# Expert stage: PSUM regrouped to one dot-product bank and three held output groups, with the output and add schedule rebuilt for five streamed groups

A Trainium2 kernel in raw Bass, reviewed for correctness before it was run.

## The reference

~~~python
import jax, jax.numpy as jnp
from jax import lax
import numpy as np
D_MODEL = 1024
BATCH = 1
SEQ = 1024
DEPTH = 1
CHUNK = 64
HEAD_DIM = 64
NORM_EPS = 1e-6
SB_HEADS = 4
SB_BLOCK = 128
SWA_HEADS = 4
SWA_KV_HEADS = 2
SWA_GROUP = SWA_HEADS // SWA_KV_HEADS
SWA_WINDOW = 128
SWA_WINDOW_CHUNKS = SWA_WINDOW // CHUNK
GLA_HEADS = 4
GLA_DK = 64
GLA_DV = 128
GLA_GATE_RANK = 16
GLA_GATE_TAU = 16.0
SB_W = SB_HEADS * HEAD_DIM
SWA_QW = SWA_HEADS * HEAD_DIM
SWA_KVW = SWA_KV_HEADS * HEAD_DIM
GLA_KW = GLA_HEADS * GLA_DK
GLA_VW = GLA_HEADS * GLA_DV
MIX_W = SB_W + SWA_QW + GLA_VW
IN_SPLITS = (SB_W, SB_W, SB_W, SWA_QW, SWA_KVW, SWA_KVW, GLA_KW, GLA_KW, GLA_VW, GLA_VW, GLA_GATE_RANK)
IN_W = sum(IN_SPLITS)
PEER_HEADS = 8
PEER_KEYS = 128
PEER_EXPERTS = PEER_KEYS * PEER_KEYS
PEER_DQ = 256
PEER_TOPK = 16
PEER_TOKEN_BLOCK = 128
kernel_name = "hybrid_sb_swa_gla_peer_trunk"
F32 = jnp.float32
def rms_norm(x, gain):
    xf = x.astype(F32)
    y = xf * lax.rsqrt(jnp.mean(xf * xf, axis=-1, keepdims=True) + NORM_EPS)
    return (y * gain.astype(F32)).astype(x.dtype)
def alibi_slopes(n):
    return jnp.asarray(2.0 ** (-8.0 * np.arange(1, n + 1) / n), dtype=F32)
def stick_breaking_attention(q, k, v):
    B, S, H, d = q.shape
    scale = d ** -0.5
    outs = []
    for i in range(S // SB_BLOCK):
        q0, q1 = i * SB_BLOCK, (i + 1) * SB_BLOCK
        z = jnp.einsum('bthd,bshd->bhts', q[:, q0:q1], k[:, :q1], preferred_element_type=F32) * scale
        t_pos = q0 + jnp.arange(SB_BLOCK)[:, None]
        s_pos = jnp.arange(q1)[None, :]
        mask = s_pos < t_pos
        log_keep = jnp.where(mask, jax.nn.log_sigmoid(-z), 0.0)
        log_surv = lax.cumsum(log_keep, axis=3, reverse=True) - log_keep
        w = jnp.where(mask, jnp.exp(jax.nn.log_sigmoid(z) + log_surv), 0.0)
        outs.append(jnp.einsum('bhts,bshd->bthd', w.astype(v.dtype), v[:, :q1]))
    return jnp.concatenate(outs, axis=1)
def swa_sink_attention(q, k, v, g_q, g_k, sinks):
    B, S, _, d = q.shape
    nC = S // CHUNK
    L = SWA_WINDOW_CHUNKS * CHUNK
    q = rms_norm(q, g_q)
    k = rms_norm(k, g_k)
    qc = q.reshape(B, nC, CHUNK, SWA_KV_HEADS, SWA_GROUP, d)
    def band(x):
        xc = x.reshape(B, nC, CHUNK, SWA_KV_HEADS, d)
        parts = [jnp.pad(xc, ((0, 0), (o, 0), (0, 0), (0, 0), (0, 0)))[:, :nC]
                 for o in range(SWA_WINDOW_CHUNKS - 1, -1, -1)]
        return jnp.concatenate(parts, axis=2)
    kb, vb = band(k), band(v)
    logits = jnp.einsum('bnqhgd,bnkhd->bnhgqk', qc, kb, preferred_element_type=F32) * d ** -0.5
    qi = (SWA_WINDOW_CHUNKS - 1) * CHUNK + jnp.arange(CHUNK)
    kj = jnp.arange(L)
    dist = jnp.abs(qi[:, None] - kj[None, :]).astype(F32)
    slopes = alibi_slopes(SWA_HEADS).reshape(SWA_KV_HEADS, SWA_GROUP)
    bias = -slopes[:, :, None, None] * dist
    key_chunk = jnp.arange(nC)[:, None] - (SWA_WINDOW_CHUNKS - 1) + kj[None, :] // CHUNK
    valid = (key_chunk >= 0)[None, :, None, None, None, :]
    logits = jnp.where(valid, logits + bias, -jnp.inf)
    sink = jnp.broadcast_to(sinks.astype(F32).reshape(SWA_KV_HEADS, SWA_GROUP, 1, 1), logits.shape[:-1] + (1,))
    probs = jax.nn.softmax(jnp.concatenate([logits, sink], axis=-1), axis=-1)[..., :L]
    o = jnp.einsum('bnhgqk,bnkhd->bnqhgd', probs.astype(v.dtype), vb)
    return o.reshape(B, S, SWA_HEADS, d)
def gated_linear_attention(q, k, v, log_a):
    B, S, H, dk = q.shape
    dv = v.shape[-1]
    nC = S // CHUNK
    def chunks(x):
        return x.reshape(B, nC, CHUNK, H, x.shape[-1]).astype(F32)
    qc = chunks(q) * dk ** -0.5
    kc, vc = chunks(k), chunks(v)
    b = jnp.cumsum(chunks(log_a), axis=2)
    b_last = b[:, :, -1:]
    q_dec = qc * jnp.exp(b)
    k_inv = kc * jnp.exp(-b)
    k_end = kc * jnp.exp(b_last - b)
    causal = jnp.tril(jnp.ones((CHUNK, CHUNK), dtype=bool))
    a_intra = jnp.where(causal, jnp.einsum('bnthd,bnshd->bnhts', q_dec, k_inv), 0.0)
    o_intra = jnp.einsum('bnhts,bnshv->bnthv', a_intra, vc)
    chunk_decay = jnp.exp(b_last[:, :, 0])
    chunk_update = jnp.einsum('bnshd,bnshv->bnhdv', k_end, vc)
    def step(state, inp):
        decay, upd = inp
        return state * decay[..., None] + upd, state
    s0 = jnp.zeros((B, H, dk, dv), F32)
    _, s_prev = lax.scan(step, s0, (jnp.moveaxis(chunk_decay, 1, 0), jnp.moveaxis(chunk_update, 1, 0)))
    s_prev = jnp.moveaxis(s_prev, 0, 1)
    o_inter = jnp.einsum('bnthd,bnhdv->bnthv', q_dec, s_prev)
    return (o_intra + o_inter).reshape(B, S, H, dv).astype(v.dtype)
def hybrid_mixer(h, w_in, g_q, g_k, sinks, w_gla_a, b_gla_a, g_out, w_out):
    B, S, _ = h.shape
    proj = h @ w_in
    offsets = np.cumsum(IN_SPLITS)[:-1].tolist()
    (sb_q, sb_k, sb_v, swa_q, swa_k, swa_v,
     gla_q, gla_k, gla_v, gla_g, gla_lr) = jnp.split(proj, offsets, axis=-1)
    def heads(x, n):
        return x.reshape(B, S, n, -1)
    o_sb = stick_breaking_attention(heads(sb_q, SB_HEADS), heads(sb_k, SB_HEADS), heads(sb_v, SB_HEADS))
    o_swa = swa_sink_attention(heads(swa_q, SWA_HEADS), heads(swa_k, SWA_KV_HEADS),
                               heads(swa_v, SWA_KV_HEADS), g_q, g_k, sinks)
    log_a = jax.nn.log_sigmoid((gla_lr @ w_gla_a + b_gla_a).astype(F32)) / GLA_GATE_TAU
    o_gla = gated_linear_attention(heads(gla_q, GLA_HEADS), heads(gla_k, GLA_HEADS),
                                   heads(gla_v, GLA_HEADS), heads(log_a, GLA_HEADS))
    g_sb, g_swa, g_gla = jnp.split(g_out, [SB_W, SB_W + SWA_QW])
    o_sb = rms_norm(o_sb, g_sb.reshape(SB_HEADS, HEAD_DIM)).reshape(B, S, SB_W)
    o_swa = rms_norm(o_swa, g_swa.reshape(SWA_HEADS, HEAD_DIM)).reshape(B, S, SWA_QW)
    o_gla = rms_norm(o_gla, g_gla.reshape(GLA_HEADS, GLA_DV)).reshape(B, S, GLA_VW) * jax.nn.silu(gla_g)
    return jnp.concatenate([o_sb, o_swa, o_gla], axis=-1) @ w_out
def peer_block(hb, w_q, keys, u, v):
    T = hb.shape[0]
    K = PEER_TOPK
    q = (hb @ w_q).reshape(T, PEER_HEADS, 2, PEER_DQ // 2)
    s = jnp.einsum('thpd,pkd->thpk', q, keys, preferred_element_type=F32)
    top_s, top_i = lax.top_k(s, K)
    cand_s = (top_s[:, :, 0, :, None] + top_s[:, :, 1, None, :]).reshape(T, PEER_HEADS, K * K)
    cand_i = (top_i[:, :, 0, :, None] * PEER_KEYS + top_i[:, :, 1, None, :]).reshape(T, PEER_HEADS, K * K)
    best_s, pos = lax.top_k(cand_s, K)
    idx = jnp.take_along_axis(cand_i, pos, axis=-1)
    g = jax.nn.softmax(best_s, axis=-1)
    act = jax.nn.gelu(jnp.einsum('thkd,td->thk', u[idx], hb, preferred_element_type=F32), approximate=False)
    return jnp.einsum('thk,thkd->td', (g * act).astype(v.dtype), v[idx])
def peer_ffn(h, w_q, keys, u, v):
    B, S, D = h.shape
    hf = h.reshape(-1, PEER_TOKEN_BLOCK, D)
    y = lax.map(lambda hb: peer_block(hb, w_q, keys, u, v), hf)
    return y.reshape(B, S, D)
def setup_inputs(seed: int = 0) -> dict:
    key = jax.random.key(seed)
    ks = jax.random.split(key, 20)
    n = jax.random.normal
    L, D = DEPTH, D_MODEL
    return {
        "x": n(ks[0], (BATCH, SEQ, D), F32),
        "c": n(ks[1], (BATCH, D), F32),
        "w_ada": n(ks[2], (L, D, 6 * D), F32) * (0.3 * D ** -0.5),
        "b_ada": n(ks[3], (L, 6 * D), F32) * 0.01,
        "g_norm_mix": 1.0 + 0.02 * n(ks[4], (L, D), F32),
        "w_in": n(ks[5], (L, D, IN_W), F32) * D ** -0.5,
        "g_q": 1.0 + 0.02 * n(ks[6], (L, HEAD_DIM), F32),
        "g_k": 1.0 + 0.02 * n(ks[7], (L, HEAD_DIM), F32),
        "sinks": 0.5 * n(ks[8], (L, SWA_HEADS), F32),
        "w_gla_a": n(ks[9], (L, GLA_GATE_RANK, GLA_KW), F32) * GLA_GATE_RANK ** -0.5,
        "b_gla_a": 0.01 * n(ks[10], (L, GLA_KW), F32),
        "g_mix_out": 1.0 + 0.02 * n(ks[11], (L, MIX_W), F32),
        "w_out": n(ks[12], (L, MIX_W, D), F32) * MIX_W ** -0.5,
        "g_norm_ffn": 1.0 + 0.02 * n(ks[13], (L, D), F32),
        "w_peer_q": n(ks[14], (L, D, PEER_HEADS * PEER_DQ), F32) * D ** -0.5,
        "peer_keys": n(ks[15], (L, 2, PEER_KEYS, PEER_DQ // 2), F32) * (PEER_DQ // 2) ** -0.5,
        "peer_u": n(ks[16], (L, PEER_EXPERTS, D), F32) * D ** -0.5,
        "peer_v": n(ks[17], (L, PEER_EXPERTS, D), F32),
    }
def reference(x, c, w_ada, b_ada, g_norm_mix, w_in, g_q, g_k, sinks, w_gla_a, b_gla_a,
              g_mix_out, w_out, g_norm_ffn, w_peer_q, peer_keys, peer_u, peer_v):
    c_act = jax.nn.silu(c)
    for l in range(DEPTH):
        mod = (c_act @ w_ada[l] + b_ada[l])[:, None, :]
        shift1, scale1, gate1, shift2, scale2, gate2 = jnp.split(mod, 6, axis=-1)
        h = rms_norm(x, g_norm_mix[l]) * (1.0 + scale1) + shift1
        x = x + gate1 * hybrid_mixer(h, w_in[l], g_q[l], g_k[l], sinks[l], w_gla_a[l], b_gla_a[l],
                                     g_mix_out[l], w_out[l])
        h = rms_norm(x, g_norm_ffn[l]) * (1.0 + scale2) + shift2
        x = x + gate2 * peer_ffn(h, w_peer_q[l], peer_keys[l], peer_u[l], peer_v[l])
    return x
_drawn_inputs = setup_inputs
def setup_inputs(seed=0):
    import zlib
    import numpy as np
    out = dict(_drawn_inputs(seed))
    spreads = {}
    factors = {'b_ada': 3.414,
     'g_norm_mix': 6.988,
     'g_q': 8.0,
     'g_k': 8.0,
     'sinks': 8.0,
     'w_gla_a': 3.623,
     'b_gla_a': 64.0,
     'g_mix_out': 21.594,
     'g_norm_ffn': 26.198}
    for name, (base, spread) in spreads.items():
        noise = np.random.default_rng([zlib.crc32(name.encode()), seed]).standard_normal(out[name].shape)
        drawn = base * np.exp(spread * noise) if base else spread * noise
        out[name] = __import__('jax').numpy.asarray(drawn.astype(out[name].dtype))
    for name, factor in factors.items():
        out[name] = (out[name] * factor).astype(out[name].dtype)
    return out
~~~

## The kernel before

This version passed the check below.

Parts that the change does not touch are left out, as marked.

~~~python
from contextlib import ExitStack
import numpy as np
import concourse.bass as bass
from concourse import mybir
F32 = mybir.dt.float32
F32R = mybir.dt.float32r
U32 = mybir.dt.uint32
ALU = mybir.AluOpType
ACT = mybir.ActivationFunctionType
AX = mybir.AxisListType
LINE = 512
P = 128
T = 1024
NT = T // P
D = 1024
KD = D // P
HALF = 512
EPS = 1e-6
HD = 64
H = 4
DV = 128
CHUNK = 64
NC = T // CHUNK
RANK = 16
TAU = 16.0
PH = 8
KEYS = 128
TOPK = 16
NEG = -1.0e30
SOFT_LINEAR = 30.0
NFM = 8
TMW = 256
NTM = 7
TM_SBV, TM_SWQ, TM_SWK, TM_SWV, TM_GV, TM_GG = 0, 256, 512, 640, 768, 1280
QKG = 6
SWA_ORDER = (0, 2, 1, 3)
NA = 4
NB_TILES = NT - NA
TA = NA * P
TBD = NB_TILES * P
PICKS = P * NA
# ... lines 42 to 48 left out
TAKEN = []
# ... lines 50 to 53 left out
EXP_AND_LN = 6
# ... lines 55 to 58 left out
def allocators(nc, ctx):
    def sb(name, shape, dt=F32):
        return ctx.enter_context(nc.sbuf_tensor(name, shape, dt, align_bytes=LINE if dt is F32R else 32))
    def ps(name, shape, dt=F32):
        return ctx.enter_context(nc.psum_tensor(name, shape, dt))
    def sem(name):
        TAKEN.append(nc.alloc_semaphore(name))
        return TAKEN[-1]
    return sb, ps, sem
class Norm:
# ... lines 69 to 101 left out
    def split_high(self, act, n):
        act.wait_ge(self.full_ready, n + 1)
        self.nc.scalar.activation(self.columns(self.hi, n), self.full[:, n % 2], ACT.Copy).then_inc(self.hi_ready, 1)
    def prepare(self, dve):
        self.nc.vector.memset(self.eps[:], EPS).then_inc(self.eps_ready, 1)
# ... lines 107 to 153 left out
def adaln_and_norm(nc, k, d, constants, hi, lo):
    with ExitStack() as ctx:
        sb, ps, sem = allocators(nc, ctx)
        norm = Norm(nc, ctx, k, d["x"], 0, (hi,), (lo,), "n1_")
        HJ = KD // 2
        BUF = 4
# ... lines 160 to 252 left out
def project_in(nc, k, d, hi, lo, fm, tm, wide_row):
    with ExitStack() as ctx:
# ... lines 255 to 259 left out
        HJ = KD // 2
        BUFS = 4
        late = [(m, h) for m in (2, 5, 4, 3) for h in range(2)]
        LAST = len(late) * KD
# ... lines 264 to 271 left out
        ADD_AT, LOG_AT, SCAN_AT, EXP_AT, SCALE_AT = 3, 5, 9, 10, 11
# ... lines 273 to 290 left out
        def evacuate(eng, n, who):
# ... lines 292 to 295 left out
            if kind == "fm":
                nc.scalar.activation(fm[:, j], out[:, n % 2, 0:T], ACT.Copy).then_inc(evacuated, 1)
            elif kind == "lr":
                nc.scalar.activation(lr, tiles(out[0:RANK, n % 2, 0:T]), ACT.Copy).then_inc(evacuated, 1)
            else:
                if j == 0:
# ... lines 302 to 304 left out
        with nc.Block(no_gpsimd_drain=True) as block:
# ... lines 306 to 328 left out
            def _(act):
# ... lines 330 to 342 left out
                for n, (kind, j, wide) in enumerate(jobs):
# ... lines 344 to 346 left out
                    nc.scalar.activation(whi[:, n % 2, 0:KD * wide], raw[:, n % 2, 0:KD * wide],
                                         ACT.Copy).then_inc(hi_ready, 1)
                    if n >= 1:
                        evacuate(act, n - 1, 0)
# ... lines 351 to 359 left out
            def _(dve):
# ... lines 361 to 412 left out
                for n, (kind, j, wide) in enumerate(jobs):
# ... lines 414 to 416 left out
                    nc.vector.tensor_tensor(wlo[:, 0:KD * wide], raw[:, n % 2, 0:KD * wide],
                                            whi[:, n % 2, 0:KD * wide].bitcast(F32), ALU.subtract).then_inc(lo_ready, 1)
                    if n >= 1:
                        evacuate(dve, n - 1, 1)
# ... lines 421 to 492 left out
def stick_breaking(nc, k, d, fm, tm, o, w_out):
    units = [(h, j) for h in range(H) for j in range(NT - 1, -1, -1)]
    REST = slice(H * HD, D)
    SQRT_AT = NT + 1
    SCALE_AT = SQRT_AT + 3
    assert SCALE_AT + 2 * NT <= len(units)
    DEPTH = 3
# ... lines 500 to 502 left out
    with ExitStack() as ctx:
# ... lines 504 to 521 left out
        with nc.Block(no_gpsimd_drain=True) as block:
# ... lines 523 to 680 left out
            def _(act):
# ... lines 682 to 688 left out
                load_exp_and_ln(nc)
                nc.scalar.activation(fm[:, 0:2], fm[:, 0:2], ACT.Copy, scale=float(HD) ** -0.5).then_inc(q_scaled, 1)
                log1p(0)
                log1p(1)
# ... lines 693 to 710 left out
def sliding_window(nc, k, d, tm, o):
    W2 = 2 * P
    with ExitStack() as ctx:
# ... lines 714 to 740 left out
        with nc.Block(no_gpsimd_drain=True) as block:
# ... lines 742 to 756 left out
            def _(act):
                for j in range(3):
                    act.wait_ge(qk_turned, j + 1)
                    src = (raw if j != 1 else turned)[:].rearrange("p a b -> p (a b)")
                    nc.scalar.activation(qk[:, j], src, ACT.Copy).then_inc(qk_ready, 1)
                nc.scalar.activation(sig[:], tm[:, :, TM_GG:TM_GG + H * DV], ACT.Sigmoid).then_inc(sig_ready, 1)
                for m in range(NT):
# ... lines 764 to 773 left out
                    first = 0 if m else H
                    nc.scalar.activation(pt[:, m % 2, first:], turned[:, first:], ACT.Copy).then_inc(pt_ready, 1)
            @block.vector
            def _(dve):
# ... lines 778 to 854 left out
def gated_linear(nc, k, d, fm, tm, decays, o):
    with ExitStack() as ctx:
# ... lines 857 to 881 left out
        with nc.Block() as block:
# ... lines 883 to 953 left out
            def _(act):
                for g in range(2):
                    act.wait_ge(kt_ready, g + 1)
                    nc.scalar.activation(kend[:, :, g * P:(g + 1) * P], big[:, g].rearrange("p (t c) -> p t c", t=NT),
                                         ACT.Copy).then_inc(k_ready, 1)
                act.wait_ge(ssq_ready, NT)
                nc.scalar.activation(ssq[:], ssq[:], ACT.Sqrt, bias=eps[:, 0:1], scale=1.0 / HD).then_inc(std_ready, 1)
                for m in range(NT):
                    act.wait_ge(out_ready, m + 1)
                    nc.scalar.activation(o[:, m, 512:T].rearrange("p (g r c) -> p r g c", g=2, r=2), out, ACT.Copy).then_inc(out_taken, 1)
            @block.vector
            def _(dve):
# ... lines 966 to 1002 left out
def split_in_place(nc, ctx, name, shape, side="left"):
    start = -(-nc.sbuf_base // LINE) * LINE
    raw = ctx.enter_context(nc.sbuf_tensor(name, shape, F32, side=side, align_bytes=LINE))
# ... lines 1006 to 1013 left out
def project_out_and_norm(nc, k, d, o, w_out, x1, his, los, load_ahead):
    with ExitStack() as ctx:
        sb, ps, sem = allocators(nc, ctx)
        SLOTS = 3
        PIECES = 4
        KQ = KD // PIECES
# ... lines 1020 to 1031 left out
        turned_ready, hi_ready, lo_ready, whi_ready, wlo_ready, y_ready, gated_ready, x1_ready, stored, \
            ssq_ready, std_ready, rstd_ready, normed, turned2_ready, full_ready, hi2_ready, lo2_ready, eps_ready \
            = map(sem, ("po_turned_ready", "po_hi_ready", "po_lo_ready", "po_whi_ready", "po_wlo_ready", "po_y_ready",
# ... lines 1035 to 1046 left out
        with nc.Block(no_gpsimd_drain=True) as block:
# ... lines 1048 to 1071 left out
            def _(act):
                def split_w(s, q):
                    if q == 0:
                        act.wait_ge(w_out.arrived[s], 16)
                    at = slice(q * KQ, (q + 1) * KQ)
                    nc.scalar.activation(whi[:, s, at], raw[s][:, at], ACT.Copy).then_inc(whi_ready, 1)
                def split_high(t):
                    act.wait_ge(turned_ready, t + 1)
                    if t >= 2:
                        act.wait_ge(y_ready, ends[t - 2] + 1)
                    nc.scalar.activation(hi[:, t % 2], turned[:, t % 2], ACT.Copy).then_inc(hi_ready, 1)
                def deviation(t):
                    act.wait_ge(x1_ready, ends[t] + 1)
# ... lines 1085 to 1088 left out
                def modulated_high(t):
                    act.wait_ge(full_ready, t + 1)
                    nc.scalar.activation(columns(his, t), blocks(t), ACT.Copy).then_inc(hi2_ready, 1)
                split_w(0, 0)
                split_high(0)
# ... lines 1094 to 1110 left out
            def _(dve):
                def split_w(s, q):
                    dve.wait_ge(whi_ready, PIECES * s + q + 1)
                    at = slice(q * KQ, (q + 1) * KQ)
                    nc.vector.tensor_tensor(wlo[s][:, at], raw[s][:, at], whi[:, s, at].bitcast(F32),
                                            ALU.subtract).then_inc(wlo_ready, 1)
                def split_low(t):
                    dve.wait_ge(hi_ready, t + 1)
                    if t >= 2:
                        dve.wait_ge(y_ready, ends[t - 2] + 1)
                    nc.vector.tensor_tensor(lo[:, t % 2], turned[:, t % 2], hi[:, t % 2].bitcast(F32),
                                            ALU.subtract).then_inc(lo_ready, 1)
                def residual(n):
                    s, t = units[n]
                    at = slice(s * HALF, (s + 1) * HALF)
                    dve.wait_ge(y_ready, n + 1)
                    nc.vector.tensor_tensor(o[:, t, at], y[:, n % 2], k.gate1[:, at], ALU.mult).then_inc(gated_ready, 1)
                    dve.wait_ge(gated_ready, n + 1)
# ... lines 1129 to 1162 left out
            def _(pe):
# ... lines 1164 to 1178 left out
                for n, (s, t) in enumerate(units):
# ... lines 1180 to 1183 left out
                    for kk in range(KD):
                        if t == 0 and kk % KQ == 0:
                            pe.wait_ge(wlo_ready, PIECES * s + kk // KQ + 1)
                        for a, b in ((hi, whi[:, s]), (hi, wlo[s]), (lo, whi[:, s])):
                            mm = nc.tensor.matmul(y[:, n % 2], a[:, t % 2, kk], b[:, kk],
                                                  start=kk == 0 and a is hi and b is not wlo[s],
                                                  stop=kk == KD - 1 and a is lo)
                    mm.then_inc(y_ready, 1)
                    if s == 0:
                        if t + 2 < NT:
# ... lines 1194 to 1198 left out
PER_HEAD = 6
PER_STEP = 18
STEPS = 4
AFTER_HEADS = 8
ROUTED = PH * PER_HEAD + AFTER_HEADS
assert ROUTED + STEPS * PER_STEP == KEYS
class Ahead:
# ... lines 1206 to 1222 left out
    def load_and_store(self, sp, n, c, more):
        if more:
            sp.wait_ge(self.ulo_ready, n + 1)
            self.load(sp, n + 2, c)
        sp.wait_ge(self.gelu_ready, n + 1)
        at = n + self.base
        dst = self.acts[at] if isinstance(n, int) else self.acts[bass.ds(at, 1)].rearrange("a i t -> (a i) t")
# ... lines 1230 to 1233 left out
    def split_high(self, act, n, c, turn, first):
        act.wait_ge(self.u_in[c], 16 * turn + 16)
        if not first:
            act.wait_ge(self.dots_ready, n - 1)
        self.nc.scalar.activation(self.uhi[:, c], self.u[:, c], ACT.Copy).then_inc(self.uhi_ready, 1)
    def split_low(self, eng, n, c, first):
        eng.wait_ge(self.uhi_ready, n + 1)
        if not first:
            eng.wait_ge(self.dots_ready, n - 1)
        eng.tensor_tensor(self.ulo[:, c], self.u[:, c], self.uhi[:, c].bitcast(F32),
                          ALU.subtract).then_inc(self.ulo_ready, 1)
    def dots(self, pe, n, c, first):
        pe.wait_ge(self.uhi_ready, n + 1)
        if not first:
            pe.wait_ge(self.gelu_ready, n - 1)
        for kk in range(KD):
            for b in (self.hi, self.lo):
# ... lines 1251 to 1257 left out
    def gelu(self, act, n, c, turn, first):
        act.wait_ge(self.dots_ready, n + 1)
        if not first:
            act.wait_ge(self.stored[c], 16 * turn)
        self.nc.scalar.activation(self.out[:, c], self.ps[:, c], ACT.Gelu).then_inc(self.gelu_ready, 1)
class ExpertInputs:
    def __init__(self, nc, ctx, d):
        sem = allocators(nc, ctx)[2]
        def sb(name, shape, dt=F32):
            return ctx.enter_context(nc.sbuf_tensor(name, shape, dt, side="right", align_bytes=LINE if dt is F32R else 32))
# ... lines 1268 to 1283 left out
    def high_u(self, act, c, turn):
        act.wait_ge(self.u_in[c], 16 * turn + 16)
        self.nc.scalar.activation(self.uhi[:, c], self.u[:, c], ACT.Copy).then_inc(self.uhi_ready, 1)
    def low_u(self, dve, n, c):
        dve.wait_ge(self.uhi_ready, n + 1)
# ... lines 1289 to 1295 left out
class RouteInputs:
    def __init__(self, nc, ctx, d):
# ... lines 1298 to 1300 left out
        self.w_in, self.const_in = nc.alloc_semaphore("ro_w_in"), nc.alloc_semaphore("ro_const_in")
# ... lines 1302 to 1305 left out
def route(nc, k, d, hi, lo, first_T, second_T, gate_T, sparse, acts, inputs, stream):
    ROWS = 3
    SHORT = 4
    WIDE = ROWS * TOPK
    CAND = WIDE + (TOPK - ROWS) * SHORT
    assert all((a + 1) * (b + 1) > TOPK for a in range(ROWS, TOPK) for b in range(SHORT, TOPK))
    LOWEST = -3.0e38
    with ExitStack() as ctx:
# ... lines 1314 to 1346 left out
        LINKS = 26
        with nc.Block(no_gpsimd_drain=True) as block:
# ... lines 1349 to 1386 left out
            def _(pe):
# ... lines 1388 to 1400 left out
                def scores(h, p, first):
# ... lines 1402 to 1407 left out
                    mm.then_inc(s_ready, 1)
                def dots(h, pair, first):
                    for c in range(2):
                        ahead.dots(pe, PER_HEAD * h + 2 * pair + c, c, first and pair == 0)
# ... lines 1412 to 1438 left out
            def _(act):
                def split(h, p):
                    act.wait_ge(w_in, 16 * h + 16)
                    nc.scalar.activation(whi[:, p], raw[:, p], ACT.Copy).then_inc(hi_ready, 1)
                def head(h, first, last):
                    def queries(p):
                        act.wait_ge(q_ready, 2 * h + p + 1)
                        if not first:
                            act.wait_ge(s_ready, 2 * h + p - 1)
                        nc.scalar.activation(qT[:, p], q_ps[:], ACT.Copy).then_inc(qT_ready, 1)
                    def scores(p):
                        act.wait_ge(s_ready, 2 * h + p + 1)
                        if not first:
                            act.wait_ge(score_used, h)
                        nc.scalar.activation(score[:, p], s_ps[:], ACT.Copy).then_inc(score_ready, 1)
                    def chunks(pair):
                        for c in range(2):
# ... lines 1456 to 1488 left out
                for n, dst in enumerate((first_T, second_T, gate_T)):
                    src = (q_ps[:], s_ps[:].rearrange("p t c -> p (t c)"), q_ps[:])[n]
                    act.wait_ge(turned_ready, n + 1)
                    nc.scalar.activation(dst[:], src[:, 0:TBD], ACT.Copy).then_inc(copied, 1)
            @block.vector
            def _(dve):
                def gates(h, count, signal=None):
# ... lines 1496 to 1500 left out
                    nc.vector.tensor_tensor(gate[:, :, bass.ds(h * TOPK, TOPK)], shifted[:],
                                            inverse[:].unsqueeze(2).to_broadcast([P, NT, TOPK]),
                                            ALU.mult).then_inc(signal or vec, 1)
                def head(h, first):
                    base = 0 if first else h * LINKS - 3
# ... lines 1506 to 1575 left out
TB = 64
NB = TBD // TB
TG = 8
def gate_matrix(nc, d, hi, lo, first_T, second_T, gate_T, scratch, acts, stream):
    with ExitStack() as ctx:
# ... lines 1581 to 1590 left out
        GPB = TB // TG
        GPI = 2 * GPB
        assert STEPS == NB // 2
        COUNT = STEPS * PER_STEP
# ... lines 1595 to 1600 left out
        with nc.Block(no_gpsimd_drain=True) as block:
# ... lines 1602 to 1619 left out
            def _(pool):
                def block_pair(step, first):
                    for g in range(GPI):
                        for c in lows_at(g):
                            ahead.split_low(pool, PER_STEP * step + c, c % 2, first and c < 2)
                block_pair(0, True)
                with pool.Fori(1, STEPS) as step:
                    block_pair(step, False)
            @block.tensor
            def _(pe):
                def block_pair(step, first):
                    for g in range(GPI):
                        pe.wait_ge(a_hot_ready, GPI * step + g + 1)
                        pe.wait_ge(b_gated, GPI * step + g + 1)
                        if not first or g >= 2:
                            pe.wait_ge(placed, GPI * step + g - 1)
                        for t in range(TG):
# ... lines 1637 to 1639 left out
                        for n in chunks_at(g):
                            ahead.dots(pe, PER_STEP * step + n, n % 2, first and n < 2)
                block_pair(0, True)
                with pe.Fori(1, STEPS) as step:
                    block_pair(step, False)
            @block.scalar
            def _(act):
                for c in range(2):
                    ahead.split_high(act, c, c, 0, True)
                def block_pair(step, first, last):
                    for g in range(GPI):
                        b = g // GPB
                        act.wait_ge(prod_ready, GPI * step + g + 1)
                        if not first and g % GPB == 0:
                            act.wait_ge(stored[b], 16 * step)
                        at = slice(g % GPB * TG, (g % GPB + 1) * TG)
                        nc.scalar.activation(out[:, b, :, at].rearrange("p j t -> p t j"), prod[:, g % 2],
                                             ACT.Copy).then_inc(placed, 1)
                        if g % GPB == GPB - 1:
                            act.wait_ge(placed, GPI * step + g + 1)
# ... lines 1660 to 1662 left out
                        for n in chunks_at(g):
                            turn = PER_STEP // 2 * step + n // 2
                            ahead.gelu(act, PER_STEP * step + n, n % 2, turn, first and n < 2)
                            if not last or n < PER_STEP - 2:
                                ahead.split_high(act, PER_STEP * step + n + 2, n % 2, turn + 1, False)
                block_pair(0, True, False)
# ... lines 1669 to 1674 left out
            def _(dve):
                dve.wait_ge(iota_in, 16)
                numbers = iota[:].unsqueeze(1).to_broadcast([P, TG, P])
                def block_pair(step, first):
                    for g in range(GPI):
                        at = bass.ds(2 * TB * step + TG * g, TG)
                        def spread(a):
                            return a.unsqueeze(2).to_broadcast([P, TG, P])
                        if not first or g >= 2:
                            dve.wait_ge(prod_ready, GPI * step + g - 1)
                        for t in range(TG):
                            token = bass.ds(2 * TB * step + TG * g + t, 1)
                            last = nc.vector.tensor_scalar(b_hot[:, g % 2, t], iota[:], second_T[:, token],
                                                           gate_T[:, token], ALU.is_equal, ALU.mult)
                        last.then_inc(b_gated, 1)
                        nc.vector.tensor_tensor(a_hot[:, g % 2], numbers, spread(first_T[:, at]),
                                                ALU.is_equal).then_inc(a_hot_ready, 1)
                block_pair(0, True)
                with dve.Fori(1, STEPS) as step:
                    block_pair(step, False)
                dve.wait_ge(ahead.dots_ready, COUNT - 1)
                stream.low_u(dve, 0, 0)
RING = 8
def experts(nc, k, d, hi, lo, total, scratch, acts, sparse, x1, result, stream):
    CH = KEYS
    ST = CH // 2
    NY = 2 * NB_TILES
    HELD = NY // 4
    ADDED = NY - HELD
    PER = PICKS // ST
    assert PER == RING
    with ExitStack() as ctx:
        sb, ps, sem = allocators(nc, ctx)
        u, uhi, ulo, v = stream.u, stream.uhi, stream.ulo, stream.v
        vhi = sb("ex_vhi", [P, 2, 2, D], F32R)
        vlo = sb("ex_vlo", [P, 2, 2, D], F32R)
        g = sb("ex_g", [P, 2, TBD])
        whi = sb("ex_whi", [P, 2, 2, TBD], F32R)
        wlo = sb("ex_wlo", [P, 2, 2, TBD], F32R)
        ring = sb("ex_ring", [P, RING, D])
        pick = sb("ex_pick", [P, P, NA])
        present = sb("ex_present", [P, 2, PER])
        dots = ps("ex_dots", [P, 2, TBD])
        held = ps("ex_held", [P, HELD, HALF])
        y = ps("ex_y", [P, 2, HALF])
        prod = ps("ex_prod", [P, 2, HALF])
        g_in, pick_in = ([sem(f"ex_{n}_in{c}") for c in range(2)] for n in ("g", "pick"))
        u_in, v_in, uhi_ready, ulo_ready = stream.u_in, stream.v_in, stream.uhi_ready, stream.ulo_ready
        row_in = [sem(f"ex_row_in{i}") for i in range(RING)]
        x1_in = [sem(f"ex_x1_in{i}") for i in range(RING)]
        gated, result_ready, stored, cleared = map(sem, ("ex_gated", "ex_result_ready", "ex_stored", "ex_cleared"))
        vhi_ready, vlo_ready, dots_ready, gelu_ready, weighted, whi_ready, wlo_ready, \
            y_ready, y_added, held_ready, pick_weighted, row_added, prod_ready = map(sem, (
                "ex_vhi_ready", "ex_vlo_ready", "ex_dots_ready",
                "ex_gelu_ready", "ex_weighted", "ex_whi_ready", "ex_wlo_ready", "ex_y_ready", "ex_y_added",
                "ex_held_ready", "ex_pick_weighted", "ex_row_added", "ex_prod_ready"))
        rows = d["peer_v"].rearrange("a i d -> (a i) d")
        places = acts[:].rearrange("a i t -> (a i t)").unsqueeze(1)
# ... lines 1733 to 1742 left out
        with nc.Block(no_gpsimd_drain=True) as block:
            @block.sync
            def _(sp):
# ... lines 1746 to 1757 left out
                def stage(s, b, first, last):
                    for c in range(2):
                        n = 2 * s + c
                        if not last or n + 2 < CH:
                            sp.wait_ge(weighted, n + 1)
                            load_g(n + 2, c)
                        if not last:
                            sp.wait_ge(ulo_ready, n + 3)
                            stream.load_u(sp, n + 4, c)
                        if not last or n + 2 < CH:
                            sp.wait_ge(vlo_ready, n + 1)
                            stream.load_v(sp, n + 2, c)
# ... lines 1770 to 1794 left out
                    element(1, PER + i)
                for s in range(ST):
                    for i in range(RING):
                        if s + 1 < ST:
                            pool.wait_ge(prod_ready, 2 * (RING * s + i + 1))
                            row(s + 1, i)
                        if s + 2 < ST:
                            if i == 0:
                                pool.wait_ge(pick_weighted, s + 1)
                            element(s + 2, PER * (s + 2) + i)
            @block.tensor
            def _(pe):
                def dot_products(n, c, first):
                    pe.wait_ge(uhi_ready, n + 1)
                    if not first:
                        pe.wait_ge(wlo_ready, n - 1)
                    for kk in range(KD):
                        for b in (hi, lo):
                            nc.tensor.matmul(dots[:, c], uhi[:, c, kk], b[:, kk], start=kk == 0 and b is hi, stop=False)
                    pe.wait_ge(ulo_ready, n + 1)
                    for kk in range(KD):
                        mm = nc.tensor.matmul(dots[:, c], ulo[:, c, kk], hi[:, kk], start=False, stop=kk == KD - 1)
                    mm.then_inc(dots_ready, 1)
                def product(dst, b, n, opens, closes):
                    t, half = n // 2, n % 2
                    for c in range(2):
                        for w, x in ((whi, vhi), (whi, vlo), (wlo, vhi)):
                            mm = nc.tensor.matmul(dst, w[:, b, c, t * P:(t + 1) * P],
                                                  x[:, b, c, half * HALF:(half + 1) * HALF],
                                                  start=opens and c == 0 and w is whi and x is vhi,
                                                  stop=closes and c == 1 and w is wlo)
                    return mm
                def outputs(s, b, part, opens, closes):
                    pe.wait_ge(wlo_ready, 2 * s + 2)
                    pe.wait_ge(vlo_ready, 2 * s + 2)
                    for n in range(3 * part, 3 * part + 3):
                        if n == 3 * part + 2:
                            product(held[:, part], b, part, opens, closes).then_inc(held_ready, 1)
                            pe.wait_ge(y_added, ADDED * s + n - 1)
                        elif not opens or n >= 2:
                            pe.wait_ge(y_added, ADDED * s + n - 1)
                        product(y[:, n % 2], b, HELD + n, True, True).then_inc(y_ready, 1)
                def stage(s, b, first, last):
                    for c in range(2):
                        dot_products(2 * s + c, c, first and b == 0)
                        if not first or b:
                            outputs(s - 1, 1 - b, c, first, False)
                run(pe, stage)
                for part in range(2):
                    outputs(ST - 1, 1, part, False, True)
            @block.scalar
            def _(act):
                def split_u(n, c, turn):
                    act.wait_ge(dots_ready, n - 1)
                    stream.high_u(act, c, turn)
                def multiply(s, b, j, first):
                    i, h = j // 2, j % 2
                    act.wait_ge(row_in[i], 16 * s + 16)
                    act.wait_ge(pick_weighted, s + 1)
                    if not first or j >= 2:
                        act.wait_ge(row_added, 2 * PER * s + j - 1)
                    nc.scalar.activation(prod[:, h], ring[:, i, h * HALF:(h + 1) * HALF], ACT.Copy,
                                         scale=present[:, b, i:i + 1]).then_inc(prod_ready, 1)
                stream.high_u(act, 1, 0)
                stream.stores_done(act)
                def stage(s, b, first, last):
                    opening = first and b == 0
                    def products(c, a, z):
                        if not opening:
                            for j in range(PER * c + a, PER * c + z):
                                multiply(s - 1, 1 - b, j, first)
                    for c in range(2):
                        n = 2 * s + c
                        act.wait_ge(dots_ready, n + 1)
                        nc.scalar.activation(dots[:, c], dots[:, c], ACT.Gelu).then_inc(gelu_ready, 1)
                        products(c, 0, 1)
                        act.wait_ge(weighted, n + 1)
                        nc.scalar.activation(whi[:, b, c], dots[:, c], ACT.Copy).then_inc(whi_ready, 1)
                        products(c, 1, 2)
                        if not last or n + 2 < CH:
                            split_u(n + 2, c, s + 1)
                        products(c, 2, 4)
                        act.wait_ge(v_in[c], 16 * s + 16)
                        if not first:
                            act.wait_ge(y_ready, ADDED * s - ADDED)
                        nc.scalar.activation(vhi[:, b, c], v[:, c], ACT.Copy).then_inc(vhi_ready, 1)
                        products(c, 4, 8)
                run(act, stage)
                for j in range(2 * PER):
                    multiply(ST - 1, 1, j, False)
            @block.vector
            def _(dve):
                def low_part(dst, high, full):
                    return nc.vector.scalar_tensor_tensor(dst, high.bitcast(F32), -1.0, full, ALU.mult, ALU.add)
                def low_u(n, c):
                    dve.wait_ge(dots_ready, n - 1)
                    stream.low_u(dve, n, c)
                def add(s, b, n, first):
                    dst = total[:, NA + (HELD + n) // 2, n % 2 * HALF:(n % 2 + 1) * HALF]
                    dve.wait_ge(y_ready, ADDED * s + n + 1)
                    if first:
                        nc.vector.tensor_copy(dst, y[:, n % 2]).then_inc(y_added, 1)
                    else:
                        nc.vector.tensor_tensor(dst, dst, y[:, n % 2], ALU.add).then_inc(y_added, 1)
                def carried(s, b, first):
                    if not first:
                        add(s - 2, b, ADDED - 1, False)
                    elif b:
                        nc.vector.memset(total[:, NT - 1, HALF:], 0.0).then_inc(cleared, 1)
                        dve.wait_ge(cleared, 1)
                def low_v(s, b, c):
                    dve.wait_ge(vhi_ready, 2 * s + c + 1)
                    for at in (slice(0, HALF), slice(HALF, D)):
                        last = low_part(vlo[:, b, c, at], vhi[:, b, c, at], v[:, c, at])
                    last.then_inc(vlo_ready, 1)
                def weigh(s, c):
                    dve.wait_ge(g_in[c], 16 * s + 16)
                    dve.wait_ge(gelu_ready, 2 * s + c + 1)
                    nc.vector.scalar_tensor_tensor(dots[:, c], g[:, c], 1.0, dots[:, c], ALU.mult, ALU.mult).then_inc(weighted, 1)
                def low_weights(s, b, c):
                    dve.wait_ge(whi_ready, 2 * s + c + 1)
                    low_part(wlo[:, b, c], whi[:, b, c], dots[:, c]).then_inc(wlo_ready, 1)
                def weigh_picks(s, b, turn):
                    at = bass.ds(PER * s, PER)
                    dve.wait_ge(pick_in[b], 16 * PER * turn + 16 * PER)
                    nc.vector.tensor_tensor(present[:, b], weights[:, at], gates[:, at], ALU.mult).then_inc(pick_weighted, 1)
                def add_row(s, j, first):
                    t, h = j // 2 % NA, j % 2
                    at = slice(h * HALF, (h + 1) * HALF)
                    dve.wait_ge(prod_ready, 2 * PER * s + j + 1)
                    if first and j < 2 * NA:
                        nc.vector.tensor_copy(total[:, t, at], prod[:, h]).then_inc(row_added, 1)
                    else:
                        dve.wait_ge(row_added, 2 * PER * s + j - 2 * NA + 1)
                        nc.vector.tensor_tensor(total[:, t, at], total[:, t, at], prod[:, h], ALU.add).then_inc(row_added, 1)
                stream.low_u(dve, 1, 1)
                def stage(s, b, first, last):
                    opening = first and b == 0
                    if not opening:
                        weigh_picks(s - 1, 1 - b, s // 2 - 1 + b)
                    def rows(c, a, z):
                        if not opening:
                            for j in range(PER * c + a, PER * c + z):
                                add_row(s - 1, j, first)
                    def sums(n):
                        if not opening:
                            add(s - 1, 1 - b, n, first)
                    for c in range(2):
                        n = 2 * s + c
                        if c:
                            sums(2)
                        else:
                            carried(s, b, first)
                        weigh(s, c)
                        rows(c, 0, 1)
                        low_weights(s, b, c)
                        rows(c, 1, 2)
                        sums(3 * c)
                        if not last or n + 2 < CH:
                            low_u(n + 2, c)
                        rows(c, 2, 4)
                        sums(3 * c + 1)
                        rows(c, 4, 5)
                        if not first:
                            dve.wait_ge(y_ready, ADDED * s - ADDED)
                        low_v(s, b, c)
                        rows(c, 5, 8)
                run(dve, stage)
                def finish(t):
                    if 0 <= 2 * (t - NA) < HELD:
                        for half in range(2):
                            at, group = slice(half * HALF, (half + 1) * HALF), 2 * (t - NA) + half
                            source = held[:, group] if group < HELD else total[:, t, at]
                            last = nc.vector.tensor_tensor(total[:, t, at], source, k.gate2[:, at], ALU.mult)
                    else:
                        last = nc.vector.tensor_tensor(total[:, t], total[:, t], k.gate2[:], ALU.mult)
                    last.then_inc(gated, 1)
# ... lines 1972 to 1975 left out
                for j in range(2 * PER):
                    add_row(ST - 1, j, False)
                    if j == 0:
                        carried(ST, 0, False)
                    if j % 2 and j // 2 < ADDED:
                        add(ST - 1, 1, j // 2, False)
                dve.wait_ge(row_added, 2 * PICKS)
                for t in range(NT):
                    if t == NA:
                        dve.wait_ge(held_ready, HELD * ST)
                        dve.wait_ge(y_added, ADDED * ST)
                    finish(t)
class Kept:
    pass
class Sparse:
    def __init__(self, nc, ctx):
        def sb(name, shape, dt=F32):
            return ctx.enter_context(nc.sbuf_tensor(name, shape, dt, side="right"))
# ... lines 1994 to 1997 left out
def trunk(nc, d, out):
    TAKEN.clear()
    x1 = nc.dram_tensor("x1_scratch", [T, D], F32)
    gates = nc.dram_tensor("gate_scratch", [NB, P, KEYS, TB], F32)
    acts = nc.dram_tensor("act_scratch", [KEYS, P, TA], F32)
    with ExitStack() as ctx:
# ... lines 2004 to 2008 left out
        with ExitStack() as mix:
            def sbm(name, shape, dt=F32):
                return mix.enter_context(nc.sbuf_tensor(name, shape, dt, side="right"))
# ... lines 2012 to 2015 left out
            with ExitStack() as parts:
# ... lines 2017 to 2019 left out
                with ExitStack() as normed:
                    hi, lo = (normed.enter_context(nc.sbuf_tensor(n, [P, KD, T], F32R, side="right", align_bytes=LINE))
# ... lines 2022 to 2032 left out
                stick_breaking(nc, k, d, fm, tm, o, w_out)
            hi_b, lo_b = sb("h2_hi_b", [P, KD, TBD], F32R), sb("h2_lo_b", [P, KD, TBD], F32R)
            picks = ctx.enter_context(ExitStack())
            sbp = allocators(nc, picks)[0]
# ... lines 2037 to 2044 left out
        first_T, second_T, gate_T = (picked.enter_context(nc.sbuf_tensor(n, [P, TBD], F32, side="right"))
# ... lines 2046 to 2099 left out
def kernel(**inputs):
# ... lines 2101 to 2104 left out
    for name, a in _layout(inputs).items():
        arrays[name + "_dram"] = a = np.ascontiguousarray(a)
        d[name] = nc.dram_tensor(name + "_dram", a.shape, mybir.dt.from_np(a.dtype), kind="ExternalInput").ap()
    out = nc.dram_tensor("out_dram", (T, D), F32, kind="ExternalOutput").ap()
# ... lines 2109 to 2112 left out
~~~

## The change

The expert stage splits eight PSUM banks between dot products, output groups held in PSUM for the whole loop, output groups streamed through `y` and summed in SBUF, and `prod`. The change shrinks `dots` to one bank and spends the freed bank on a third held group, so the vector engine makes five adds per stage instead of six. The tensor engine now waits for the previous low weights before it reuses `dots`. The `y` bank is chosen by `(n + b) % 2` because five is odd, and `weigh` moves ahead of the adds so that the single dots bank turns round sooner.

~~~diff
--- before.py
+++ after.py
@@ -1698,9 +1698,9 @@
 def experts(nc, k, d, hi, lo, total, scratch, acts, sparse, x1, result, stream):
     CH = KEYS
     ST = CH // 2
     NY = 2 * NB_TILES
-    HELD = NY // 4
+    HELD = 3
     ADDED = NY - HELD
     PER = PICKS // ST
     assert PER == RING
     with ExitStack() as ctx:
@@ -1713,9 +1713,9 @@
         wlo = sb("ex_wlo", [P, 2, 2, TBD], F32R)
         ring = sb("ex_ring", [P, RING, D])
         pick = sb("ex_pick", [P, P, NA])
         present = sb("ex_present", [P, 2, PER])
-        dots = ps("ex_dots", [P, 2, TBD])
+        dots = ps("ex_dots", [P, TBD])
         held = ps("ex_held", [P, HELD, HALF])
         y = ps("ex_y", [P, 2, HALF])
         prod = ps("ex_prod", [P, 2, HALF])
         g_in, pick_in = ([sem(f"ex_{n}_in{c}") for c in range(2)] for n in ("g", "pick"))
@@ -1806,15 +1806,15 @@
             def _(pe):
                 def dot_products(n, c, first):
                     pe.wait_ge(uhi_ready, n + 1)
                     if not first:
-                        pe.wait_ge(wlo_ready, n - 1)
+                        pe.wait_ge(wlo_ready, n)
                     for kk in range(KD):
                         for b in (hi, lo):
-                            nc.tensor.matmul(dots[:, c], uhi[:, c, kk], b[:, kk], start=kk == 0 and b is hi, stop=False)
+                            nc.tensor.matmul(dots[:], uhi[:, c, kk], b[:, kk], start=kk == 0 and b is hi, stop=False)
                     pe.wait_ge(ulo_ready, n + 1)
                     for kk in range(KD):
-                        mm = nc.tensor.matmul(dots[:, c], ulo[:, c, kk], hi[:, kk], start=False, stop=kk == KD - 1)
+                        mm = nc.tensor.matmul(dots[:], ulo[:, c, kk], hi[:, kk], start=False, stop=kk == KD - 1)
                     mm.then_inc(dots_ready, 1)
                 def product(dst, b, n, opens, closes):
                     t, half = n // 2, n % 2
                     for c in range(2):
@@ -1826,18 +1826,17 @@
                     return mm
                 def outputs(s, b, part, opens, closes):
                     pe.wait_ge(wlo_ready, 2 * s + 2)
                     pe.wait_ge(vlo_ready, 2 * s + 2)
-                    for n in range(3 * part, 3 * part + 3):
-                        if n == 3 * part + 2:
-                            product(held[:, part], b, part, opens, closes).then_inc(held_ready, 1)
+                    for n in (range(2, 5) if part else range(2)):
+                        if not opens or n >= 2:
                             pe.wait_ge(y_added, ADDED * s + n - 1)
-                        elif not opens or n >= 2:
-                            pe.wait_ge(y_added, ADDED * s + n - 1)
-                        product(y[:, n % 2], b, HELD + n, True, True).then_inc(y_ready, 1)
+                        product(y[:, (n + b) % 2], b, HELD + n, True, True).then_inc(y_ready, 1)
+                        if n < HELD:
+                            product(held[:, n], b, n, opens, closes).then_inc(held_ready, 1)
                 def stage(s, b, first, last):
                     for c in range(2):
-                        dot_products(2 * s + c, c, first and b == 0)
+                        dot_products(2 * s + c, c, first and b == 0 and c == 0)
                         if not first or b:
                             outputs(s - 1, 1 - b, c, first, False)
                 run(pe, stage)
                 for part in range(2):
@@ -1865,12 +1864,12 @@
                                 multiply(s - 1, 1 - b, j, first)
                     for c in range(2):
                         n = 2 * s + c
                         act.wait_ge(dots_ready, n + 1)
-                        nc.scalar.activation(dots[:, c], dots[:, c], ACT.Gelu).then_inc(gelu_ready, 1)
+                        nc.scalar.activation(dots[:], dots[:], ACT.Gelu).then_inc(gelu_ready, 1)
                         products(c, 0, 1)
                         act.wait_ge(weighted, n + 1)
-                        nc.scalar.activation(whi[:, b, c], dots[:, c], ACT.Copy).then_inc(whi_ready, 1)
+                        nc.scalar.activation(whi[:, b, c], dots[:], ACT.Copy).then_inc(whi_ready, 1)
                         products(c, 1, 2)
                         if not last or n + 2 < CH:
                             split_u(n + 2, c, s + 1)
                         products(c, 2, 4)
@@ -1892,11 +1891,11 @@
                 def add(s, b, n, first):
                     dst = total[:, NA + (HELD + n) // 2, n % 2 * HALF:(n % 2 + 1) * HALF]
                     dve.wait_ge(y_ready, ADDED * s + n + 1)
                     if first:
-                        nc.vector.tensor_copy(dst, y[:, n % 2]).then_inc(y_added, 1)
+                        nc.vector.tensor_copy(dst, y[:, (n + b) % 2]).then_inc(y_added, 1)
                     else:
-                        nc.vector.tensor_tensor(dst, dst, y[:, n % 2], ALU.add).then_inc(y_added, 1)
+                        nc.vector.tensor_tensor(dst, dst, y[:, (n + b) % 2], ALU.add).then_inc(y_added, 1)
                 def carried(s, b, first):
                     if not first:
                         add(s - 2, b, ADDED - 1, False)
                     elif b:
@@ -1909,12 +1908,12 @@
                     last.then_inc(vlo_ready, 1)
                 def weigh(s, c):
                     dve.wait_ge(g_in[c], 16 * s + 16)
                     dve.wait_ge(gelu_ready, 2 * s + c + 1)
-                    nc.vector.scalar_tensor_tensor(dots[:, c], g[:, c], 1.0, dots[:, c], ALU.mult, ALU.mult).then_inc(weighted, 1)
+                    nc.vector.scalar_tensor_tensor(dots[:], g[:, c], 1.0, dots[:], ALU.mult, ALU.mult).then_inc(weighted, 1)
                 def low_weights(s, b, c):
                     dve.wait_ge(whi_ready, 2 * s + c + 1)
-                    low_part(wlo[:, b, c], whi[:, b, c], dots[:, c]).then_inc(wlo_ready, 1)
+                    low_part(wlo[:, b, c], whi[:, b, c], dots[:]).then_inc(wlo_ready, 1)
                 def weigh_picks(s, b, turn):
                     at = bass.ds(PER * s, PER)
                     dve.wait_ge(pick_in[b], 16 * PER * turn + 16 * PER)
                     nc.vector.tensor_tensor(present[:, b], weights[:, at], gates[:, at], ALU.mult).then_inc(pick_weighted, 1)
@@ -1940,21 +1939,22 @@
                         if not opening:
                             add(s - 1, 1 - b, n, first)
                     for c in range(2):
                         n = 2 * s + c
+                        weigh(s, c)
                         if c:
-                            sums(2)
+                            sums(1)
                         else:
                             carried(s, b, first)
-                        weigh(s, c)
                         rows(c, 0, 1)
                         low_weights(s, b, c)
                         rows(c, 1, 2)
-                        sums(3 * c)
+                        sums(2 * c)
                         if not last or n + 2 < CH:
                             low_u(n + 2, c)
                         rows(c, 2, 4)
-                        sums(3 * c + 1)
+                        if c:
+                            sums(3)
                         rows(c, 4, 5)
                         if not first:
                             dve.wait_ge(y_ready, ADDED * s - ADDED)
                         low_v(s, b, c)
~~~

## The check

The check is the build for the chip, then a run in the instruction-level simulator with its race detector on. The run must end, and the outputs must be finite and agree with the reference within bounds. The ways it can end:

A. it passes
B. a data race: two accesses to the same memory (SBUF, PSUM or DRAM) that nothing orders, a PSUM bank conflict among them
C. a semaphore race: a wait that different increments can meet, or an increment or clear that is not ordered with a wait and can change what the wait sees
D. deadlock or hang: instructions wait on each other for ever, whether the build finds the cycle, the simulator stops, or the run times out
E. NaN or inf turns up in an output or on the way
F. wrong values: finite, but they differ from the reference by more than the check allows
G. a read of memory that was never written or still holds another tile's data, or an access out of bounds
H. the build refuses the kernel: no space, an operand or instruction that the hardware rules do not allow, or a check of the builder such as low-precision accumulation
I. the chip stops the program with an error

## The review, before the run

**PSUM space.** `dots` takes 1 bank, `held` 3, `y` 2 and `prod` 2, which is 8 of 8. Each matmul output is 512 fp32, one bank, as the Trainium skill's PSUM page requires. The held groups keep separate banks, so one group's `start` cannot clear another's bits. Safe.

**Single `dots` bank.** The order is PE, ACT Gelu, DVE `weigh`, ACT copy to `whi`, DVE `low_weights`. The last reader signals `wlo_ready`. PE waits `pe.wait_ge(wlo_ready, n)` before dot product n, so n-1 is fully consumed. Only n = 0 skips the wait. Safe.

**`y` banks.** Product number q = 5s+n writes bank q % 2. This equals `(n + b) % 2`, since b is the parity of s at every call: `add(s - 1, 1 - b, n, first)`, `add(s - 2, b, ADDED - 1, False)`, and the tail with (62, 0) and (63, 1). PE waits for `y_added` >= q-1, so add q-2 is done. Safe.

**Counts.** Each stage adds n = 0, 1, 2, 3 through `sums`, and n = 4 through `carried` one stage later. The tail adds (62, 4) and then (63, 0..4). `y_added` ends at 320 = `ADDED * ST`, and `held_ready` ends at 192 = `HELD * ST`.

**Deadlock.**
- Part 0, n = 1 needs `y_added` >= 5(s-1), the carried add. That add follows `weigh(s, 0)`, which needs dot 2s, issued earlier on PE.
- Dot 2s+1 needs `low_weights(s, 0)`, which does not wait on part 0.
- Part 1, n = 4 needs add 2, which DVE issues after `low_weights(s, 1)`.
- The ACT products need `row_added` values from earlier rows.

No cycle found.

**Reuse of `vhi`, `vlo`, `whi`, `wlo`.** `y_ready` >= 5(s-1) means product n = 4 of stage s-2 is done. It is the last matmul of that stage, after held group 2. `whi` and `wlo` are covered by `dots_ready`, since dot 2s follows `outputs(s-2, 1)` on PE. Safe.

**Destinations in `total`: least trust.** PE computes streamed group HELD+n, and `product` places it with `t, half = n // 2, n % 2` on that group number. The add uses `dst = total[:, NA + (HELD + n) // 2, n % 2 * HALF:(n % 2 + 1) * HALF]`. The tile comes from HELD+n but the half comes from n alone. With HELD = 2 the parities agreed. With HELD = 3 they are opposite:

| n | group | computed for | added into |
|---|---|---|---|
| 0 | 3 | tile 5, half 1 | tile 5, half 0 |
| 1 | 4 | tile 6, half 0 | tile 6, half 1 |
| 2 | 5 | tile 6, half 1 | tile 6, half 0 |
| 3 | 6 | tile 7, half 0 | tile 7, half 1 |
| 4 | 7 | tile 7, half 1 | tile 7, half 0 |

Tiles 6 and 7 therefore have their column halves exchanged. In `finish(5)`, group 2 writes `held[:, 2]` times `gate2` over half 0, which discards group 3. Group 3 then reads `total[:, 5, HALF:]`, which nothing in the expert stage wrote.

The clear is misaligned as well. `nc.vector.memset(total[:, NT - 1, HALF:], 0.0)` zeroes tile 7 half 1, but the carried group n = 4 accumulates into half 0. Its first add, at stage 2, reads bytes this stage never initialised. `finish` indexes by the true group number, so nothing downstream undoes the exchange.

The remaining question is the form of the failure. The allocation of `total` is not shown. Earlier phases fill most of SBUF (`fm`, `tm`, `o` and the split activations), so the uninitialised halves most likely hold finite leftovers. The exchanged halves of tile 6 are finite in any case, and the expert outputs are far larger than any tolerance. If those bytes were never written they are NaN, and a stale-read check could stop the run first.

**Races.** Each accumulation into one `dst` is ordered through `y_ready`, PE's `y_added` wait and the earlier add. The misplaced accesses are ordered the same way, so the race detector has nothing to report.

Chances: A 2, B 3, C 1, D 3, E 12, F 66, G 11, H 1, I 1.

Forecast: F

## The result

The version read memory that it had not written, or went out of bounds.

~~~text
RuntimeError: Attempt to read data for sbuf tensor total (id: 136) accessed memory that's potentially conflicting with
  - h2_lo_a (line 61, 
~~~

## The repair

A later version passed the same check. Against the failing version:

~~~diff
--- before.py
+++ after.py
@@ -1883,19 +1883,19 @@
                     multiply(ST - 1, 1, j, False)
             @block.vector
             def _(dve):
                 def low_part(dst, high, full):
                     return nc.vector.scalar_tensor_tensor(dst, high.bitcast(F32), -1.0, full, ALU.mult, ALU.add)
                 def low_u(n, c):
                     dve.wait_ge(dots_ready, n - 1)
                     stream.low_u(dve, n, c)
                 def add(s, b, n, first):
-                    dst = total[:, NA + (HELD + n) // 2, n % 2 * HALF:(n % 2 + 1) * HALF]
+                    dst = total[:, NA + (HELD + n) // 2, (HELD + n) % 2 * HALF:((HELD + n) % 2 + 1) * HALF]
                     dve.wait_ge(y_ready, ADDED * s + n + 1)
                     if first:
                         nc.vector.tensor_copy(dst, y[:, (n + b) % 2]).then_inc(y_added, 1)
                     else:
                         nc.vector.tensor_tensor(dst, dst, y[:, (n + b) % 2], ALU.add).then_inc(y_added, 1)
                 def carried(s, b, first):
                     if not first:
                         add(s - 2, b, ADDED - 1, False)
                     elif b:
~~~

## Why

**The fault.** The change sets `HELD = 3` but leaves the destination of the streamed adds as it was:

`dst = total[:, NA + (HELD + n) // 2, n % 2 * HALF:(n % 2 + 1) * HALF]`

Streamed product n is output group HELD + n. The tile index uses that group number, while the column half uses n alone. `product` computes `t, half = n // 2, n % 2` from the group number it is given, `HELD + n`. With HELD = 2, n and HELD + n have the same parity, so the shortcut was exact. With HELD = 3 the parities are opposite, and every streamed group lands in the wrong half.

**How the message arises.** The first adds of the first four streamed groups miss their halves without reading `total`; the first add of the last streamed group, group 7, is the one that reads unwritten bytes.

- In stage 1, the first stage with adds, `carried` takes its `elif b:` branch. It clears `total[:, NT - 1, HALF:]`, which is tile 7, half 1.
- The `sums` calls of the same stage run `add(0, 0, n, True)` for n = 0 to 3. Each is a `tensor_copy`, which only writes. They fill tile 5 half 0, tile 6 half 1, tile 6 half 0 and tile 7 half 1. The last one overwrites the cleared half.
- In stage 2, `carried` calls `add(0, 0, 4, False)`. Its tile is 4 + 7 // 2 = 7 and its half is 4 % 2 = 0. It runs `tensor_tensor(dst, dst, y[:, (n + b) % 2], ALU.add)`, which reads `dst`.

Nothing in the code shown has written tile 7, half 0 of `total` by then. The tool reports a read of `total` that conflicts with `h2_lo_a`, so `total` occupies space that `h2_lo_a` had, and the bytes read still belonged to it.

A second unwritten read would follow in `finish(5)`. Group 2 is written over tile 5 half 0, which loses group 3. Group 3's source is then `total[:, 5, HALF:]`, which no add wrote. In vector-engine order it comes after the stage loop, so the run stops before it.

**The repair.** The repaired line takes the half from `(HELD + n) % 2`. Group 7 then goes to tile 7 half 1, which the existing memset clears before the first accumulating read. Group 6 is copied to tile 7 half 0, groups 4 and 5 to tile 6 halves 0 and 1, and group 3 to tile 5 half 1, where `finish` looks for it. This cures the fault and does not merely silence the check: a memset of the other half would have stopped that read, but left the columns exchanged (not run).

The repair's other lines are context. The single `dots` bank, the `(n + b) % 2` choice of `y` bank, the new wait on `wlo_ready` and the reordered adds are the same in the failing and the passing version, so they did not cause this failure.

**Not settled.** The message is cut off and names no instruction. That the stage-2 add is the reading instruction follows from program order, and rests on `run` making stages 0 and 1 the `first` pair; its lines are left out. The allocation of `total` and `h2_lo_a` is left out too. No run shows the values the failing version would have produced.

## On a chip

Yes, by the code: tiles 6 and 7 would get their halves exchanged, group 3 would be lost, tile 7 half 0 would accumulate onto leftover bytes, and tile 5 half 1 would be leftovers times `gate2`. The result would be wrong whether or not any checker objects to the stale read. This rests on the code alone; no chip run is shown.

## The review in hindsight

The review named the cause and the line, then chose F instead of G. The deciding step for the cause was comparing the two uses of the group number: "The tile comes from HELD+n but the half comes from n alone." Its table is correct in every row. It also found both unwritten reads, the stage-2 carried add and `finish(5)`.

The letter went wrong at "the uninitialised halves most likely hold finite leftovers". That assumes a simulated read of such bytes returns a value. The simulator refuses a read like this add's of bytes that still belong to an earlier tile, and the review's own remark that earlier phases fill most of SBUF is the condition under which that refusal applies here. Bytes never written by anyone would have held NaN, so neither case is one of finite leftovers.

Ordering would have decided it. The unwritten read happens in stage 2 of the vector engine's loop, while a comparison of values happens only after the run ends. The review noted that "a stale-read check could stop the run first" but still gave that outcome 11 in 100.

Its closed suspicions hold up: the passing version keeps the single `dots` bank, the `y` bank choice and the add schedule unchanged.

## What to carry to other kernels

When a constant that offsets an index changes parity, check every place that takes a quotient and a remainder of that index: both must come from the same number. An expression such as `n % 2` in place of `(HELD + n) % 2` is right only while the offset is even. For each accumulator region, also match the write or clear that starts it to the first read-modify-write by exact slice; a misplaced destination can surface as a read of another tensor's bytes before any wrong value is compared.
